# Moving one weight-half split per norm onto GpSimd, and reordering the norm, mixer-step and dense-opening work on ScalarE and VectorE

A Trainium2 kernel in raw Bass, reviewed for correctness before it was run.

## The reference

~~~python
import math
import jax, jax.numpy as jnp
from jax import lax
import numpy as np
D_MODEL = 1024
BATCH = 1
SEQ = 256
DEPTH = 2
N_HEADS = 8
HEAD_DIM = 64
V_HEAD_DIM = 2 * HEAD_DIM
ATTN_QK_W = N_HEADS * 2 * HEAD_DIM
ATTN_V_W = N_HEADS * V_HEAD_DIM
Q_BLOCK = 128
CONV_W = 1024
CONV_K = 3
NUM_BUCKETS = 32
MAX_DISTANCE = 128
FF_DENSE = 2816
N_EXPERTS = 8
TOP_K = 2
FF_EXPERT = 3584
RMS_EPS = 1e-6
IN_W = 2 * ATTN_QK_W + ATTN_V_W + 3 * CONV_W + 2 * D_MODEL
N_DENSE_LAYERS = (DEPTH + 1) // 2
N_MOE_LAYERS = DEPTH // 2
kernel_name = "hybrid_diffattn_shortconv_moe_trunk"
def lambda_init_fn(layer_idx):
    return 0.8 - 0.6 * math.exp(-0.3 * layer_idx)
def rmsnorm(x, g):
    xf = x.astype(jnp.float32)
    y = xf * lax.rsqrt(jnp.mean(xf * xf, axis=-1, keepdims=True) + RMS_EPS)
    return (y * g.astype(jnp.float32)).astype(x.dtype)
def t5_causal_bucket(dist):
    max_exact = NUM_BUCKETS // 2
    is_small = dist < max_exact
    d = jnp.maximum(dist, 1).astype(jnp.float32)
    large = max_exact + (jnp.log(d / max_exact) / math.log(MAX_DISTANCE / max_exact)
                         * (NUM_BUCKETS - max_exact)).astype(jnp.int32)
    large = jnp.minimum(large, NUM_BUCKETS - 1)
    return jnp.where(is_small, dist, large)
def diff_attention(q, k, v, bias_dist, lam, lam_init, subln_g):
    B, S = q.shape[0], q.shape[1]
    nblk = S // Q_BLOCK
    scale = HEAD_DIM ** -0.5
    qb = q.reshape(B, nblk, Q_BLOCK, N_HEADS, 2, HEAD_DIM).swapaxes(0, 1)
    kf = k.astype(jnp.float32)
    vf = v.astype(jnp.float32)
    kpos = jnp.arange(S, dtype=jnp.int32)
    g = subln_g.astype(jnp.float32) * (1.0 - lam_init)
    def one_block(args):
        blk, qblk = args
        qpos = blk * Q_BLOCK + jnp.arange(Q_BLOCK, dtype=jnp.int32)
        dist = qpos[:, None] - kpos[None, :]
        bias = bias_dist[:, jnp.maximum(dist, 0)]
        s = jnp.einsum('bqhmd,bkhmd->bhmqk', qblk.astype(jnp.float32) * scale, kf)
        s = s + bias[None, :, None]
        s = jnp.where(dist >= 0, s, -jnp.inf)
        p = jax.nn.softmax(s, axis=-1)
        w = p[:, :, 0] - lam * p[:, :, 1]
        o = jnp.einsum('bhqk,bkhe->bqhe', w, vf)
        o = o * lax.rsqrt(jnp.mean(o * o, axis=-1, keepdims=True) + RMS_EPS) * g
        return o
    out = lax.map(one_block, (jnp.arange(nblk, dtype=jnp.int32), qb))
    return out.swapaxes(0, 1).reshape(B, S, ATTN_V_W).astype(q.dtype)
def short_gated_conv(h, gate_b, gate_c, conv_w):
    u = gate_c * h
    up = jnp.pad(u, ((0, 0), (CONV_K - 1, 0), (0, 0)))
    S = h.shape[1]
    y = conv_w[0] * up[:, 0:S] + conv_w[1] * up[:, 1:S + 1] + conv_w[2] * up[:, 2:S + 2]
    return gate_b * y
def swiglu(h, w_gu, w_down):
    gu = h @ w_gu
    g, u = jnp.split(gu, 2, axis=-1)
    return (jax.nn.silu(g) * u) @ w_down
def moe_swiglu(h, router_w, w_gu, w_down):
    B, S, D = h.shape
    xf = h.reshape(B * S, D)
    logits = (xf @ router_w).astype(jnp.float32)
    top_v, top_i = lax.top_k(logits, TOP_K)
    gates = jax.nn.softmax(top_v, axis=-1)
    cw = jnp.sum(jax.nn.one_hot(top_i, N_EXPERTS, dtype=jnp.float32) * gates[..., None], axis=1)
    cw = cw.astype(h.dtype)
    out = jnp.zeros_like(xf)
    for e in range(N_EXPERTS):
        out = out + cw[:, e:e + 1] * swiglu(xf, w_gu[e], w_down[e])
    return out.reshape(B, S, D)
def setup_inputs(seed: int = 0) -> dict:
    key = jax.random.key(seed)
    ks = jax.random.split(key, 17)
    f32 = jnp.float32
    nrm = lambda k, shape, s: (jax.random.normal(k, shape, f32) * s)
    x = jax.random.normal(ks[0], (BATCH, SEQ, D_MODEL), f32)
    rel_bias = nrm(ks[1], (NUM_BUCKETS, N_HEADS), 0.5)
    mix_norm_g = 1.0 + nrm(ks[2], (DEPTH, D_MODEL), 0.02)
    w_in = nrm(ks[3], (DEPTH, D_MODEL, IN_W), D_MODEL ** -0.5)
    lam_qk = nrm(ks[4], (DEPTH, 4, HEAD_DIM), 0.1)
    subln_g = 1.0 + nrm(ks[5], (DEPTH, V_HEAD_DIM), 0.02)
    conv_w = nrm(ks[6], (DEPTH, CONV_K, CONV_W), CONV_K ** -0.5)
    w_o_attn = nrm(ks[7], (DEPTH, ATTN_V_W, D_MODEL), ATTN_V_W ** -0.5)
    w_o_conv = nrm(ks[8], (DEPTH, CONV_W, D_MODEL), CONV_W ** -0.5)
    w_o = nrm(ks[9], (DEPTH, D_MODEL, D_MODEL), D_MODEL ** -0.5)
    ffn_norm_g = 1.0 + nrm(ks[10], (DEPTH, D_MODEL), 0.02)
    dense_w_gate_up = nrm(ks[11], (N_DENSE_LAYERS, D_MODEL, 2 * FF_DENSE), D_MODEL ** -0.5)
    dense_w_down = nrm(ks[12], (N_DENSE_LAYERS, FF_DENSE, D_MODEL), FF_DENSE ** -0.5)
    router_w = nrm(ks[13], (N_MOE_LAYERS, D_MODEL, N_EXPERTS), D_MODEL ** -0.5)
    expert_w_gate_up = nrm(ks[14], (N_MOE_LAYERS, N_EXPERTS, D_MODEL, 2 * FF_EXPERT), D_MODEL ** -0.5)
    expert_w_down = nrm(ks[15], (N_MOE_LAYERS, N_EXPERTS, FF_EXPERT, D_MODEL), FF_EXPERT ** -0.5)
    final_norm_g = 1.0 + nrm(ks[16], (D_MODEL,), 0.02)
    return {"x": x, "rel_bias": rel_bias, "mix_norm_g": mix_norm_g, "w_in": w_in,
            "lam_qk": lam_qk, "subln_g": subln_g, "conv_w": conv_w,
            "w_o_attn": w_o_attn, "w_o_conv": w_o_conv, "w_o": w_o,
            "ffn_norm_g": ffn_norm_g, "dense_w_gate_up": dense_w_gate_up,
            "dense_w_down": dense_w_down, "router_w": router_w,
            "expert_w_gate_up": expert_w_gate_up, "expert_w_down": expert_w_down,
            "final_norm_g": final_norm_g}
def reference(x, rel_bias, mix_norm_g, w_in, lam_qk, subln_g, conv_w, w_o_attn, w_o_conv, w_o,
              ffn_norm_g, dense_w_gate_up, dense_w_down, router_w, expert_w_gate_up,
              expert_w_down, final_norm_g):
    B, S, D = x.shape
    dists = jnp.arange(S, dtype=jnp.int32)
    bias_dist = rel_bias.astype(jnp.float32)[t5_causal_bucket(dists)].T
    offs = np.cumsum([ATTN_QK_W, ATTN_QK_W, ATTN_V_W, CONV_W, CONV_W, CONV_W, D_MODEL]).tolist()
    for l in range(DEPTH):
        h = rmsnorm(x, mix_norm_g[l])
        z = h @ w_in[l]
        q, k, v, ch, cb, cc, ga, gc = jnp.split(z, offs, axis=-1)
        q = q.reshape(B, S, N_HEADS, 2, HEAD_DIM)
        k = k.reshape(B, S, N_HEADS, 2, HEAD_DIM)
        v = v.reshape(B, S, N_HEADS, V_HEAD_DIM)
        lq = lam_qk[l].astype(jnp.float32)
        lam_init = lambda_init_fn(l)
        lam = jnp.exp(jnp.sum(lq[0] * lq[1])) - jnp.exp(jnp.sum(lq[2] * lq[3])) + lam_init
        a = diff_attention(q, k, v, bias_dist, lam, lam_init, subln_g[l])
        c = short_gated_conv(ch, cb, cc, conv_w[l])
        merged = jax.nn.sigmoid(ga) * (a @ w_o_attn[l]) + jax.nn.sigmoid(gc) * (c @ w_o_conv[l])
        x = x + merged @ w_o[l]
        h = rmsnorm(x, ffn_norm_g[l])
        if l % 2 == 0:
            f = swiglu(h, dense_w_gate_up[l // 2], dense_w_down[l // 2])
        else:
            f = moe_swiglu(h, router_w[l // 2], expert_w_gate_up[l // 2], expert_w_down[l // 2])
        x = x + f
    return rmsnorm(x, final_norm_g)
_drawn_inputs = setup_inputs
def setup_inputs(seed=0):
    import zlib
    import numpy as np
    out = dict(_drawn_inputs(seed))
    spreads = {}
    factors = {}
    for name, (base, spread) in spreads.items():
        noise = np.random.default_rng([zlib.crc32(name.encode()), seed]).standard_normal(out[name].shape)
        drawn = base * np.exp(spread * noise) if base else spread * noise
        out[name] = __import__('jax').numpy.asarray(drawn.astype(out[name].dtype))
    for name, factor in factors.items():
        out[name] = (out[name] * factor).astype(out[name].dtype)
    return out
~~~

## The kernel before

This version passed the check below.

Parts that the change does not touch are left out, as marked.

~~~python
import math
from contextlib import ExitStack
import concourse.bass as bass
from concourse import mybir
P = 128
F32 = mybir.dt.float32
F32R = mybir.dt.float32r
I32 = mybir.dt.int32
ALU = mybir.AluOpType
ACT = mybir.ActivationFunctionType
AX = mybir.AxisListType.X
D = 1024
SEQ = 256
TT = SEQ // P
KC = D // P
HEADS = 8
HD = 64
NBUCKETS = 32
EPS = 1e-6
DEPTH = 2
FF = 2816
FE = 3584
EXPERTS = 8
CHUNK = 512
HALF = 2048
RAW = 6
SPLIT = 3
FFW = 256
FSTEPS = FF // FFW
MSTEPS = FE // CHUNK
SLOTS = 3
COLS = EXPERTS + SLOTS + 1
LINE = 384
BIG = 1e30
MIX_HALVES = 44
DENSE_HALVES = 3 * FSTEPS
BLOCK_HALVES = 6 * MSTEPS
CYCLES = BLOCK_HALVES // RAW
# ... lines 39 to 41 left out
UNIT = [("q", 0), ("k", 0), ("v", 0), ("q", 1), ("k", 1), ("v", 1), ("ch", 0), ("cc", 0), ("cb", 0),
        ("ch", 1), ("cc", 1), ("cb", 1), ("ga", 0), ("ga", 1), ("gc", 0), ("gc", 1),
        ("conv", 0), ("conv", 1), ("attn", 0), ("attn", 1), ("wo", 0), ("wo", 1)]
UNITS = len(UNIT)
W_IN_COL = {"q": 0, "k": D, "v": 2 * D, "ch": 3 * D, "cb": 4 * D, "cc": 5 * D, "ga": 6 * D, "gc": 7 * D}
S_CONV, S_ATTN, S_WO = (2 * UNIT.index((kind, 0)) for kind in ("conv", "attn", "wo"))
# ... lines 48 to 66 left out
JOBS = mixer_jobs()
JOB_BANKS = {"scores": (4, 5), "turn_w": (6,), "values": (7,), "turn_a": (7,),
             "turn_qk": (6, 7), "turn_u": (6, 7), "turn_b": (6, 7), "turn_m": (6, 7)}
TURNS_OF_ROWS = ("turn_qk", "turn_u", "turn_b")
# ... lines 71 to 80 left out
BANK_AT, JOB_BEFORE, BANK_USES, LAST_JOB = count_bank_uses()
ROW_UNITS = [("q", 0), ("k", 0), ("q", 1), ("k", 1), ("cb", 0), ("cb", 1)]
ACT_ROWS = {(layer, u): 2 * (6 * layer + i + 1) for layer in range(DEPTH) for i, u in enumerate(ROW_UNITS)}
NORM_AT = {0: 0, 1: MIX_HALVES, 2: MIX0[1], 3: MOE0}
NORM_BANK = {0: 0, 1: 4, 2: 0, 3: 4}
X_ADDS = {1: 4, 2: 8, 3: 12}
def lambda_init(layer):
    return 0.8 - 0.6 * math.exp(-0.3 * layer)
def build(nc, x, rel_bias, mix_norm_g, w_in, lam_qk, subln_g, conv_w, w_o_attn, w_o_conv, w_o,
          ffn_norm_g, dense_gu, dense_down, router_w, expert_gu, expert_down, final_norm_g,
          bucket_of, out):
    lines = nc.dram_tensor("bias_lines", (HEADS, P, LINE), F32, kind="Internal").ap()
    with ExitStack() as ctx:
        def sb(name, shape, dt=F32):
            return ctx.enter_context(nc.sbuf_tensor(name, shape, dt))
        def sem(name):
            return ctx.enter_context(nc.semaphore(name))
# ... lines 98 to 100 left out
        X = sb("X", [P, TT, D])
# ... lines 102 to 168 left out
        bank = [ctx.enter_context(nc.psum_tensor(f"bank{b}", [P, CHUNK], F32)) for b in range(8)]
# ... lines 170 to 233 left out
        col_ready, moe_step = sem("col_ready"), sem("moe_step")
        def load_half(sp, n, src, cyc=0):
            if n >= RAW:
                sp.wait_ge(lo_ready, n - RAW + 1 + RAW * cyc)
            dst = w_raw[:, n % RAW, :]
            sp.dma_start(dst.rearrange("p (a b) -> p a b", a=src.shape[1]), src).then_inc(landed[n % RAW], 16)
        def split_hi(act, n, cyc=0):
            act.wait_ge(landed[n % RAW], 16 * (n // RAW + 1) + 16 * cyc)
            if n >= SPLIT:
                act.wait_ge(half_used, n - SPLIT + 1 + RAW * cyc)
            act.activation(w_hi[:, n % SPLIT, :], w_raw[:, n % RAW, :], ACT.Copy).then_inc(hi_ready, 1)
        def split_lo(dve, n, cyc=0):
            dve.wait_ge(hi_ready, n + 1 + RAW * cyc)
            dve.tensor_tensor(w_lo[:, n % SPLIT, :], w_raw[:, n % RAW, :], w_hi[:, n % SPLIT, :],
                              ALU.subtract).then_inc(lo_ready, 1)
        def product(pe, dst, hi, lo, whi, wlo, first, last):
            pe.matmul(dst, hi, whi, start=first, stop=False, skip_group_check=True)
            pe.matmul(dst, hi, wlo, start=False, stop=False, skip_group_check=True)
            return pe.matmul(dst, lo, whi, start=False, stop=last, skip_group_check=True)
        def half_parts(n, rows_, c):
            a = w_hi[:, n % SPLIT, :].rearrange("p (k c) -> p k c", k=rows_)[:, c]
            b = w_lo[:, n % SPLIT, :].rearrange("p (k c) -> p k c", k=rows_)[:, c]
            return a, b
        def unit_out(eng, layer, u):
            kind, i = UNIT[u]
            if kind in ("q", "k", "cb"):
                eng.wait_ge(act_rows, ACT_ROWS[layer, (kind, i)])
            else:
                ready, per_layer = {"v": (v_ready, 4), "ch": (ch_ready, 4), "cc": (dve_rows, 4),
                                    "ga": (sig_ready, 8), "gc": (sig_ready, 8), "conv": (merged_conv, 4),
                                    "attn": (merged_attn, 4), "wo": (x_new, 8)}[kind]
                eng.wait_ge(ready, per_layer * layer + 2 * i + (6 if kind == "gc" else 2))
        def job_out(eng, layer, job):
            kind, i = job
            head, both = HEADS * layer + i, 2 * layer + i
            if kind == "scores":
                eng.wait_ge(biased, head + 1)
            elif kind == "turn_w":
                eng.wait_ge(wgtT_ready, head + 1)
            elif kind == "values":
                eng.wait_ge(o_out, head + 1)
            elif kind == "turn_a":
                eng.wait_ge(aT_lo_ready, head + 1)
            elif kind == "turn_qk":
                eng.wait_ge(qk_ready, 2 * (4 * layer + i) + 2)
            elif kind == "turn_u":
                eng.wait_ge(uT_ready, 2 * both + 2)
            elif kind == "turn_b":
                eng.wait_ge(c_ready, 2 * both + 2)
            else:
                eng.wait_ge(mT_lo_ready, 2 * both + 2)
        def job_in_bank(eng, layer, job, b):
            eng.wait_ge(bank_full[b], BANK_USES[b] * layer + BANK_AT[job, b])
        def rows_turned(eng, layer, s):
            past = [j for t in range(s) for j in JOBS[t] if j[0] in TURNS_OF_ROWS]
            if past:
                job_in_bank(eng, layer, past[-1], 7)
        def cols_of(w, c0, hf):
            return w.rearrange("(k p) n -> p k n", p=P)[:, 4 * hf:4 * hf + 4, c0:c0 + CHUNK]
        def mixer_source(layer, s):
# ... lines 294 to 304 left out
        def _(sp):
            for t in range(TT):
                sp.dma_start(X[:, t, :], x[0, P * t:P * t + P, :]).then_inc(x_in[t], 16)
            sp.dma_start(gain, mix_norm_g[0].partition_broadcast(P)).then_inc(gain_in, 16)
            load_half(sp, 0, mixer_source(0, 0))
# ... lines 310 to 320 left out
            for c0, j0, n in ((0, SEQ - 1, P), (P, SEQ - 1 - P, 2 * P)):
                sp.dma_start(bias[:, :, c0:c0 + n],
                             bass.AP(tensor=lines.tensor, offset=j0,
                                     ap=[[LINE - 1, P], [P * LINE, HEADS], [1, n]])).then_inc(bias_in, 16)
            for s in range(RAW + 2, MIX_HALVES):
                load_half(sp, s, mixer_source(0, s))
# ... lines 327 to 361 left out
            for t in range(TT):
                sp.wait_ge(hrow_ready, 2 * 4 + t + 1)
                sp.dma_start(out[0, P * t:P * t + P, :], hrow[:, t, :]).then_inc(out_sent, 16)
            sp.wait_ge(out_sent, 16 * TT)
        @block.gpsimd
        def _(pool):
# ... lines 368 to 376 left out
                      allow_small_or_imprecise_dtypes=True).then_inc(const_ready, 1)
            pool.affine_select(out=earlier[:, :, :], in_=ones[:, 0:EXPERTS * EXPERTS].rearrange("p (e j) -> p e j", e=EXPERTS),
                               compare_op=ALU.is_gt, fill=0.0, base=0,
                               pattern=[[1, EXPERTS], [-1, EXPERTS]], channel_multiplier=0).then_inc(const_ready, 1)
            count = [3]
            def chain(ins):
                count[0] += 1
                ins.then_inc(pool_step, 1)
                pool.wait_ge(pool_step, count[0])
            for i in range(SLOTS):
                chain(pool.memset(slot_no[:, i, :], float(i)))
            chain(pool.iota(src[:, 0, :], pattern=[[1, EXPERTS]], base=0, channel_multiplier=0,
                            allow_small_or_imprecise_dtypes=True))
            chain(pool.memset(seats[:, :, EXPERTS:COLS], 0.0))
            chain(pool.memset(ctl[:, :], 0.0))
            pool.wait_ge(gsub_ready, 1)
            v, t_, y = head_nw[0][:, :], head_nw[1][:, :], head_nwi[:, :].bitcast(F32)
            for head in range(DEPTH * HEADS):
                pool.wait_ge(o_ss, 2 * head + 2)
                chain(pool.tensor_scalar(v, head_ss[:, :], 1.0 / P, EPS, ALU.mult, ALU.add))
                chain(pool.tensor_scalar(head_nwi[:, :], v.bitcast(I32), -0.5, float(0x5F3759DF), ALU.mult, ALU.add))
                chain(pool.tensor_scalar(v, v, -0.5, None, ALU.mult))
                for _ in range(3):
                    chain(pool.tensor_tensor(t_, y, y, ALU.mult))
                    chain(pool.tensor_tensor(t_, t_, v, ALU.mult))
                    chain(pool.tensor_scalar(t_, t_, 1.5, None, ALU.add))
                    chain(pool.tensor_tensor(y, t_, y, ALU.mult))
                pool.wait_ge(o_out, head + 1)
                for t in range(TT):
                    pool.tensor_scalar(arow[:, t, :], arow[:, t, :], y[:, t:t + 1], None, ALU.mult).then_inc(scaled, 1)
                for t in range(TT):
                    pool.wait_ge(scaled, 2 * head + t + 1)
                    pool.tensor_tensor(arow[:, t, :], arow[:, t, :], gsub[:, head // HEADS, :],
                                       ALU.mult).then_inc(arow_ready, 1)
            for t in range(TT):
                pool.wait_ge(hr_hi_ready, t + 1)
                pool.tensor_tensor(hr_lo[:, t, :], hrow[:, t, :], hr_hi[:, t, :], ALU.subtract).then_inc(hr_lo_ready, 1)
            pool.wait_ge(places_out, 1)
            chain(pool.tensor_scalar(over[:, :], places[:, 2, :], float(P), None, ALU.is_gt))
            a, b = over, count_a
            for step in (1, 2, 4):
                chain(pool.tensor_copy(b[:, 0:step], a[:, 0:step]))
                chain(pool.tensor_tensor(b[:, step:EXPERTS], a[:, step:EXPERTS], a[:, 0:EXPERTS - step], ALU.add))
                a, b = b, (count_b if b is count_a else count_a)
# ... lines 421 to 443 left out
        def _(act):
            def bias_lines():
                for h in range(HEADS):
                    act.wait_ge(line_ps, h + 1)
                    act.activation(bias[:, h, :], bank[4 + h % 4][:, 0:LINE], ACT.Copy).then_inc(line_sb, 1)
                    if h == 0:
                        act.wait_ge(conv_ps, 1)
                        act.activation(convT[:, :, :, :].rearrange("p l w c -> p (l w c)"),
                                       bank[4][:, LINE:LINE + DEPTH * 3 * KC], ACT.Copy).then_inc(conv_sb, 1)
                    if h % 4 == 3:
                        act.wait_ge(line_sb, h + 1)
                        act.dma_start(lines[h - 3:h + 1].rearrange("h p j -> p h j"),
                                      bias[:, h - 3:h + 1, :]).then_inc(line_out, 16)
                act.wait_ge(lam_sums, 1)
                act.activation(lam4[:, :, :], lam4[:, :, :], ACT.Exp).then_inc(lam_exp, 1)
            def norm_sums(q):
                if q:
                    act.wait_ge(hrow_ready, 2 * q)
                for t in range(TT):
                    if q == 0:
                        act.wait_ge(x_in[t], 16)
                    else:
                        act.wait_ge(x_new, X_ADDS[q] - 2 * (TT - 1 - t))
                    if q or t:
                        act.wait_ge(ss_ready, 2 * q + t)
                    act.activation(part[:, :], X[:, t, :], ACT.Square,
                                   accum_out=ssq[:, t:t + 1]).then_inc(ss_ready, 1)
            def norm_hi(q, t):
                for g in range(2):
                    act.wait_ge(norm_ps, 4 * q + 2 * t + g + 1)
                    act.activation(k_tok(hT_hi)[:, 4 * g:4 * g + 4, P * t:P * t + P],
                                   bank_quads(NORM_BANK[q] + 2 * t + g), ACT.Copy).then_inc(hT_hi_ready, 1)
            def norm(q):
                norm_sums(q)
                if q == 0:
                    split_hi(act, 0)
                norm_hi(q, 0)
                split_hi(act, NORM_AT[q] + 1)
                norm_hi(q, 1)
            def next_gain(q, source):
                act.wait_ge(hrow_ready, 2 * q)
                act.wait_ge(cT_lo_ready, q + 1)
                act.dma_start(gain, source.partition_broadcast(P)).then_inc(gain_in, 16)
            def mixer(layer):
                n0 = MIX0[layer]
                for s in range(MIX_HALVES + 1):
                    if s < MIX_HALVES - 1:
# ... lines 491 to 493 left out
                        act.activation(rtr_hi[:, :], rtr[:, :], ACT.Copy).then_inc(rtr_hi_ready, 1)
                    if s == 2 and layer == 0:
                        bias_lines()
                    if s == 30 and layer == 0:
                        next_gain(1, ffn_norm_g[0])
                    if s == 30 and layer == 1:
                        next_gain(3, ffn_norm_g[1])
                        act.dma_start(rtr[:, :].rearrange("p (k e) -> p k e", e=EXPERTS),
                                      router_w[0].rearrange("(k p) e -> p k e", p=P)).then_inc(rtr_in, 16)
                    for u in range(UNITS):
                        if last_half(u) != s - 1:
                            continue
                        banks = [bank[2 * (u % 2) + t] for t in range(TT)]
                        kind, i = UNIT[u]
                        if kind in ("conv", "attn", "wo"):
                            continue
                        if kind != "cc":
                            act.wait_ge(half_used, n0 + s)
                        if kind in ("q", "k", "cb"):
                            rows_turned(act, layer, s)
                            for t in range(TT):
                                act.activation(tok_c(rows)[:, t], banks[t][:, :], ACT.Copy,
                                               scale=HD ** -0.5 if kind == "q" else 1.0).then_inc(act_rows, 1)
                        if kind == "v":
                            for t in range(TT):
                                act.activation(v_rows[:, t, CHUNK * i:CHUNK * (i + 1)], banks[t][:, :],
                                               ACT.Copy).then_inc(v_ready, 1)
                        if kind == "ch":
                            for t in range(TT):
                                act.activation(tok_c(part)[:, t], banks[t][:, :], ACT.Copy).then_inc(ch_ready, 1)
                        if kind == "ga":
                            if i:
# ... lines 526 to 528 left out
                        if kind == "gc":
                            if i == 0:
                                job_in_bank(act, layer, ("scores", HEADS - 1), 5)
                            for t in range(TT):
                                act.activation(sig_conv[:, t, CHUNK * i:CHUNK * (i + 1)], banks[t][:, :],
                                               ACT.Sigmoid).then_inc(sig_ready, 1)
                    for kind, i in JOBS[s - 1] if s else []:
                        def full(b):
                            job_in_bank(act, layer, (kind, i), b)
                        if kind == "scores":
                            act.wait_ge(biased, HEADS * layer + i + 1)
                            for t, c0, c1 in ((0, 0, P), (1, P, LINE)):
                                for m in range(2):
                                    act.activation(prob[:, m, c0:c1], prob[:, m, c0:c1], ACT.Exp,
                                                   bias=nmax[:, 2 * t + m:2 * t + m + 1],
                                                   accum_out=psum_row[:, 2 * t + m:2 * t + m + 1]).then_inc(exp_ready, 1)
                        if kind == "turn_w":
                            full(6)
                            if i or layer:
                                pl, ph = (layer, i - 1) if i else (layer - 1, HEADS - 1)
                                job_in_bank(act, pl, ("values", ph), 7)
                            act.activation(wgtT[:, :], bank[6][:, 0:LINE], ACT.Copy).then_inc(wgtT_ready, 1)
                        if kind == "values":
                            full(7)
                            if i or layer:
                                pl, ph = (layer, i - 1) if i else (layer - 1, HEADS - 1)
                                job_in_bank(act, pl, ("turn_a", ph), 7)
                            for t in range(TT):
                                act.activation(squares[:, t, :], bank[7][:, P * t:P * t + P], ACT.Square,
                                               accum_out=head_ss[:, t:t + 1]).then_inc(o_ss, 1)
                            act.activation(arow[:, :, :].rearrange("p t e -> p (t e)"), bank[7][:, 0:SEQ],
                                           ACT.Copy).then_inc(o_out, 1)
# ... lines 561 to 590 left out
            def dense():
                def silu(m):
                    for t in range(TT):
                        act.wait_ge(d_rows, 2 * m + 1)
                        act.activation(tok_c(part)[:, t, 0:FFW], bank[t][:, 0:FFW], ACT.Silu).then_inc(d_silu, 1)
                def turn_hi(m):
                    act.wait_ge(d_turn, m + 1)
                    act.activation(ffT_hi, bank[2][:, :], ACT.Copy).then_inc(d_hi, 1)
                n0 = DENSE0
                split_hi(act, n0 + 2)
                split_hi(act, n0 + 3)
                act.wait_ge(half_used, n0 + 2)
                silu(0)
                with act.Fori(0, (FSTEPS - 1) // 2) as it:
                    for i in range(2):
                        m = 2 * it + 1 + i
                        n = n0 + 2 + 3 * i
                        split_hi(act, n + 2, it)
                        turn_hi(m - 1)
                        split_hi(act, n + 3, it)
                        split_hi(act, n + 4, it)
                        act.wait_ge(half_used, n + 2 + RAW * it)
                        silu(m)
                turn_hi(FSTEPS - 1)
            def experts():
                act.wait_ge(hrow_ready, 8)
                for t in range(TT):
                    act.activation(hr_hi[:, t, :], hrow[:, t, :], ACT.Copy).then_inc(hr_hi_ready, 1)
                split_hi(act, MOE0 + 2)
                act.wait_ge(gap_ready, 1)
                act.activation(gap[:, :], gap[:, :], ACT.Exp).then_inc(gap_exp, 1)
                act.wait_ge(seats_ready, 1)
                act.activation(places[:, :, :].rearrange("p a e -> p (a e)"), bank[5][:, 0:3 * EXPERTS],
# ... lines 624 to 634 left out
                def silu(b, m):
                    act.wait_ge(e_rows, MSTEPS * b + m + 1)
                    act.activation(part[:, 0:CHUNK], bank[0][:, :], ACT.Silu).then_inc(e_silu, 1)
                def turn_hi(b, m):
                    act.wait_ge(e_turn, MSTEPS * b + m + 1)
                    act.activation(ffT_hi, bank[2][:, :], ACT.Copy).then_inc(e_hi, 1)
                def block(b, opening=False):
# ... lines 642 to 655 left out
                    with act.Fori(1, MSTEPS) as m:
# ... lines 657 to 659 left out
                        for i in range(7, 11):
                            split_hi(act, MOE0 + i, cm)
                        act.wait_ge(half_used, MOE0 + 8 + RAW * cm)
                        silu(b, m)
                        split_hi(act, MOE0 + 11, cm)
# ... lines 665 to 680 left out
            norm(1)
            act.wait_ge(hrow_ready, 4)
            act.dma_start(gain, mix_norm_g[1].partition_broadcast(P)).then_inc(gain_in, 16)
            dense()
            norm(2)
            mixer(1)
            norm(3)
            act.wait_ge(hrow_ready, 8)
            act.dma_start(gain, final_norm_g.partition_broadcast(P)).then_inc(gain_in, 16)
            blocks = experts()
            act.wait_ge(e_rows, MSTEPS * EXPERTS)
            for t in range(TT):
                act.wait_ge(x_add, 4 * blocks + 2 * (t + 1))
                act.activation(part[:, :], X[:, t, :], ACT.Square, accum_out=ssq[:, t:t + 1]).then_inc(ss_ready, 1)
                act.wait_ge(ss_ready, 8 + t + 1)
        @block.vector
        def _(dve):
# ... lines 698 to 702 left out
            def rsqrt_of(sums, scale, t_):
# ... lines 704 to 711 left out
                return y
            def norm_rows(q, t):
                dve.wait_ge(ss_ready, 2 * q + t + 1)
                y = rsqrt_of(ssq[:, t:t + 1], 1.0 / D, slice(t, t + 1))
                dve.wait_ge(gain_in, 16 * (q + 1))
                dve.scalar_tensor_tensor(out=hrow[:, t, :], in0=X[:, t, :], scalar=y, in1=gain,
                                         op0=ALU.mult, op1=ALU.mult).then_inc(hrow_ready, 1)
            def add_sums(q, t):
                if t == 0:
                    dve.wait_ge(sum_ps, q)
                else:
                    dve.wait_ge(half_used, NORM_AT[q])
                for hf in range(2):
                    b = 4 + 2 * t + hf if q == 2 else 2 * hf + t
                    cols = slice(CHUNK * hf, CHUNK * (hf + 1))
                    dve.tensor_tensor(X[:, t, cols], X[:, t, cols], bank[b][:, :], ALU.add).then_inc(x_new, 1)
            def norm(q):
                for t in range(TT):
                    if q:
                        add_sums(q, t)
                    norm_rows(q, t)
                if q == 0:
                    split_lo(dve, 0)
                norm_lo(q, 0)
                split_lo(dve, NORM_AT[q] + 1)
                norm_lo(q, 1)
            def norm_lo(q, t):
                for g in range(2):
                    dve.wait_ge(hT_hi_ready, 4 * q + 2 * t + g + 1)
                    dve.tensor_tensor(k_tok(hT_lo)[:, 4 * g:4 * g + 4, P * t:P * t + P],
                                      bank_quads(NORM_BANK[q] + 2 * t + g),
                                      k_tok(hT_hi)[:, 4 * g:4 * g + 4, P * t:P * t + P],
                                      ALU.subtract).then_inc(hT_lo_ready, 1)
            def mixer(layer):
                n0 = MIX0[layer]
                for s in range(MIX_HALVES + 1):
                    if s == 1 and layer == 0:
                        constants()
                    if s == 8 and layer == 0:
                        lambdas()
                    def full(b):
                        job_in_bank(dve, layer, (kind, i), b)
                    jobs = JOBS[s - 1] if s else []
                    for kind, i in jobs:
                        if kind == "scores":
                            for m in range(2):
                                full(4 + m)
                                if i == 0 and m == 0 and layer == 0:
                                    dve.wait_ge(bias_in, 16 * 2)
                                chain(dve.tensor_tensor(prob[:, m, :], bank[4 + m][:, 0:LINE], bias[:, i, :],
                                                        ALU.add))
                            chain(dve.tensor_reduce(nmax[:, 0:2], prob[:, :, 0:P], AX, ALU.max, negate=True))
                            dve.tensor_reduce(nmax[:, 2:4], prob[:, :, P:LINE], AX, ALU.max,
                                              negate=True).then_inc(biased, 1)
                    if s < MIX_HALVES - 1:
                        split_lo(dve, n0 + s + 2)
                    if s == 38 and layer == 1:
                        dve.wait_ge(rtr_hi_ready, 1)
                        dve.tensor_tensor(rtr_lo[:, :], rtr[:, :], rtr_hi[:, :],
                                          ALU.subtract).then_inc(rtr_lo_ready, 1)
                    for u in range(UNITS):
                        if last_half(u) != s - 1:
                            continue
                        banks = [bank[2 * (u % 2) + t] for t in range(TT)]
                        kind, i = UNIT[u]
# ... lines 777 to 779 left out
                        if kind in ("cc", "conv", "attn"):
                            dve.wait_ge(half_used, n0 + s)
                        if kind == "cc":
                            dve.wait_ge(ch_ready, 4 * layer + 2 * i + 2)
# ... lines 784 to 792 left out
                        if kind == "attn":
                            for t in range(TT):
                                dve.tensor_tensor(sig_attn[i][:, t], banks[t][:, :], sig_attn[i][:, t],
                                                  ALU.mult).then_inc(merged_attn, 1)
                            dve.wait_ge(merged_attn, 4 * layer + 2 * i + 2)
                            dve.wait_ge(merged_conv, 4 * layer + 2 * i + 2)
                            for t in range(TT):
                                dve.tensor_tensor(merged[:, t, cols], sig_attn[i][:, t], sig_conv[:, t, cols],
                                                  ALU.add).then_inc(merged_ready, 1)
                    for kind, i in jobs:
                        head = HEADS * layer + i
                        if kind == "scores":
                            dve.wait_ge(exp_ready, 4 * head + 4)
                            chain(dve.reciprocal(recip[:, :], psum_row[:, :]))
                            chain(dve.tensor_scalar(recip[:, 1:4:2], recip[:, 1:4:2], neg_lam[:, layer:layer + 1],
                                                    None, ALU.mult))
                            if head:
                                pl, ph = (layer, i - 1) if i else (layer - 1, HEADS - 1)
                                job_in_bank(dve, pl, ("turn_w", ph), 6)
# ... lines 812 to 816 left out
                            for t, c0, c1 in ((0, 0, P), (1, P, LINE)):
                                dve.scalar_tensor_tensor(out=wgt[:, c0:c1], in0=prob[:, 1, c0:c1],
                                                         scalar=recip[:, 2 * t + 1:2 * t + 2], in1=wgt[:, c0:c1],
                                                         op0=ALU.mult, op1=ALU.add).then_inc(wgt_ready, 1)
                            dve.wait_ge(wgt_ready, 2 * head + 2)
                        if kind == "turn_a":
                            dve.wait_ge(aT_hi_ready, head + 1)
                            dve.tensor_tensor(k_tok(aT_lo)[:, i, :], bank[7][:, 0:SEQ], k_tok(aT_hi)[:, i, :],
                                              ALU.subtract).then_inc(aT_lo_ready, 1)
                        if kind == "turn_u":
# ... lines 827 to 829 left out
                            for tap in (1, 0):
                                for c in range(4):
                                    w = convT[:, layer, tap, 4 * i + c:4 * i + c + 1]
                                    src = uT[:, c, tap:tap + SEQ]
                                    ins = dve.scalar_tensor_tensor(out=yTv[:, c, :], in0=src, scalar=w,
                                                                   in1=yTv[:, c, :], op0=ALU.mult, op1=ALU.add)
                                    ins.then_inc(dve_step if tap else yT_ready, 1)
                                if tap:
                                    count[0] += 4
# ... lines 839 to 846 left out
                            dve.tensor_tensor(k_tok(cT_lo)[:, 4 * i:4 * i + 4, :], yTv,
                                              k_tok(cT_hi)[:, 4 * i:4 * i + 4, :],
                                              ALU.subtract).then_inc(cT_lo_ready, 1)
                        if kind == "turn_m":
                            for t in range(TT):
                                dve.wait_ge(mT_hi_ready, 2 * (2 * layer + i) + t + 1)
                                dve.tensor_tensor(k_tok(hT_lo)[:, 4 * i:4 * i + 4, P * t:P * t + P], bank_quads(6 + t),
                                                  k_tok(hT_hi)[:, 4 * i:4 * i + 4, P * t:P * t + P],
                                                  ALU.subtract).then_inc(mT_lo_ready, 1)
            def dense():
                def gated(m):
                    for t in range(TT):
                        dve.wait_ge(d_silu, 2 * m + t + 1)
                        if t == 0:
                            dve.wait_ge(d_lo, m + 1)
                        dve.tensor_tensor(tok_c(rows)[:, t, 0:FFW], bank[t][:, FFW:2 * FFW], tok_c(part)[:, t, 0:FFW],
                                          ALU.mult).then_inc(d_rows, 1)
                def turn_lo(m):
                    dve.wait_ge(d_hi, m + 1)
                    dve.tensor_tensor(ffT_lo, bank[2][:, :], ffT_hi, ALU.subtract).then_inc(d_lo, 1)
                n0 = DENSE0
                split_lo(dve, n0 + 2)
                split_lo(dve, n0 + 3)
                gated(0)
                with dve.Fori(0, (FSTEPS - 1) // 2) as it:
                    for i in range(2):
                        m = 2 * it + 1 + i
                        n = n0 + 2 + 3 * i
                        split_lo(dve, n + 2, it)
                        turn_lo(m - 1)
                        split_lo(dve, n + 3, it)
                        split_lo(dve, n + 4, it)
                        gated(m)
# ... lines 880 to 927 left out
            def experts():
# ... lines 929 to 952 left out
                def add_scattered(b):
                    for i, bk in enumerate((6, 7, 3, 6)):
                        t, hf = i // 2, i % 2
                        dve.wait_ge(scatter_ps, 4 * b + i + 1)
                        dve.tensor_tensor(X[:, t, CHUNK * hf:CHUNK * (hf + 1)], X[:, t, CHUNK * hf:CHUNK * (hf + 1)],
                                          bank[bk][:, :], ALU.add).then_inc(x_add, 1)
                def gated(b, m):
                    dve.wait_ge(e_silu, MSTEPS * b + m + 1)
                    dve.wait_ge(e_lo, MSTEPS * b + m + 1)
                    dve.tensor_tensor(rows[:, 0:CHUNK], bank[1][:, :], part[:, 0:CHUNK], ALU.mult).then_inc(e_rows, 1)
                def turn_lo(b, m):
                    dve.wait_ge(e_hi, MSTEPS * b + m + 1)
# ... lines 965 to 1019 left out
            dve.wait_ge(relb_in, 16)
            dve.tensor_copy(relb_bc, relb[:, :].unsqueeze(2).to_broadcast([64, HEADS, P])).then_inc(relb_ready, 1)
            mixer(0)
            norm(1)
# ... lines 1024 to 1033 left out
        def _(pe):
            def bias_lines():
                n = DEPTH * 3 * KC
                pe.wait_ge(conv_in, 16)
                pe.transpose(bank[4][:, LINE:LINE + n], conv_rows[:, :], ident[0:n, 0:n]).then_inc(conv_ps, 1)
                pe.wait_ge(bucket_in, 16)
                pe.wait_ge(relb_ready, 1)
# ... lines 1041 to 1047 left out
            def norm_turn(q):
                for t in range(TT):
                    pe.wait_ge(hrow_ready, 2 * q + t + 1)
                    for g in range(2):
                        for c in range(4):
# ... lines 1053 to 1055 left out
            def mixer(layer):
                n0 = MIX0[layer]
                def half(s, tiles):
                    u, hf = unit_of(s)
                    hi, lo = {"conv": (k_tok(cT_hi), k_tok(cT_lo)),
                              "attn": (k_tok(aT_hi), k_tok(aT_lo))}.get(UNIT[u][0], (k_tok(hT_hi), k_tok(hT_lo)))
                    pe.wait_ge(lo_ready, n0 + s + 1)
                    for t in tiles:
                        for c in range(4):
# ... lines 1065 to 1069 left out
                for s in range(MIX_HALVES):
# ... lines 1071 to 1075 left out
                    if s == S_ATTN:
                        pe.wait_ge(aT_lo_ready, HEADS * (layer + 1))
                    if s in (S_WO, S_WO + 2):
                        pe.wait_ge(mT_lo_ready, 4 * layer + 2 * (hf + 1))
# ... lines 1080 to 1094 left out
                    for job in JOBS[s]:
                        kind, i = job
                        for b in JOB_BANKS[kind]:
# ... lines 1098 to 1101 left out
                            else:
                                pe.wait_ge(line_sb, HEADS)
                        head = HEADS * layer + i
                        if kind in ("turn_qk", "turn_u", "turn_b"):
# ... lines 1106 to 1123 left out
                        if kind == "scores":
                            pe.wait_ge(qk_ready, 8 * layer + (4 if i < 4 else 8))
                            for m in range(2):
                                r = slice(HD * m, HD * m + HD)
# ... lines 1128 to 1341 left out
_INS = ["x", "rel_bias", "mix_norm_g", "w_in", "lam_qk", "subln_g", "conv_w", "w_o_attn", "w_o_conv", "w_o",
        "ffn_norm_g", "dense_w_gate_up", "dense_w_down", "router_w", "expert_w_gate_up", "expert_w_down",
        "final_norm_g"]
def kernel(**inputs):
# ... lines 1346 to 1350 left out
    for name in _INS:
        arrays[f"in_{name}"] = np.ascontiguousarray(inputs[name])
        args.append(nc.dram_tensor(f"in_{name}", arrays[f"in_{name}"].shape, F32, kind="ExternalInput").ap())
    arrays["bucket_of"] = bucket_lines()
    args.append(nc.dram_tensor("bucket_of", arrays["bucket_of"].shape, F32, kind="ExternalInput").ap())
    out = nc.dram_tensor("out", (1, SEQ, D), F32, kind="ExternalOutput").ap()
# ... lines 1357 to 1359 left out
~~~

## The change

Around each of the four norms, VectorE is the busy engine. The low-part split of half `NORM_AT[q] + 1` is therefore given to GpSimd through `norm_split(q)`, and VectorE rejoins with a wait on `lo_ready`. For the later norms, the two token tiles are pipelined so that tile 0's transposes and splits run while tile 1 is summed. In the mixer, ScalarE runs the softmax exponentials ahead of the unit copies and VectorE issues its split later in the step. The dense opening runs the first SiLU and gating before the fourth split.

~~~diff
--- before.py
+++ after.py
@@ -241,11 +241,11 @@
             act.wait_ge(landed[n % RAW], 16 * (n // RAW + 1) + 16 * cyc)
             if n >= SPLIT:
                 act.wait_ge(half_used, n - SPLIT + 1 + RAW * cyc)
             act.activation(w_hi[:, n % SPLIT, :], w_raw[:, n % RAW, :], ACT.Copy).then_inc(hi_ready, 1)
-        def split_lo(dve, n, cyc=0):
-            dve.wait_ge(hi_ready, n + 1 + RAW * cyc)
-            dve.tensor_tensor(w_lo[:, n % SPLIT, :], w_raw[:, n % RAW, :], w_hi[:, n % SPLIT, :],
+        def split_lo(eng, n, cyc=0):
+            eng.wait_ge(hi_ready, n + 1 + RAW * cyc)
+            eng.tensor_tensor(w_lo[:, n % SPLIT, :], w_raw[:, n % RAW, :], w_hi[:, n % SPLIT, :],
                               ALU.subtract).then_inc(lo_ready, 1)
         def product(pe, dst, hi, lo, whi, wlo, first, last):
             pe.matmul(dst, hi, whi, start=first, stop=False, skip_group_check=True)
             pe.matmul(dst, hi, wlo, start=False, stop=False, skip_group_check=True)
@@ -382,17 +382,19 @@
             def chain(ins):
                 count[0] += 1
                 ins.then_inc(pool_step, 1)
                 pool.wait_ge(pool_step, count[0])
+            def norm_split(q):
+                split_lo(pool, NORM_AT[q] + 1)
+            norm_split(0)
             for i in range(SLOTS):
                 chain(pool.memset(slot_no[:, i, :], float(i)))
             chain(pool.iota(src[:, 0, :], pattern=[[1, EXPERTS]], base=0, channel_multiplier=0,
                             allow_small_or_imprecise_dtypes=True))
             chain(pool.memset(seats[:, :, EXPERTS:COLS], 0.0))
             chain(pool.memset(ctl[:, :], 0.0))
-            pool.wait_ge(gsub_ready, 1)
             v, t_, y = head_nw[0][:, :], head_nw[1][:, :], head_nwi[:, :].bitcast(F32)
-            for head in range(DEPTH * HEADS):
+            def head_norm(head):
                 pool.wait_ge(o_ss, 2 * head + 2)
                 chain(pool.tensor_scalar(v, head_ss[:, :], 1.0 / P, EPS, ALU.mult, ALU.add))
                 chain(pool.tensor_scalar(head_nwi[:, :], v.bitcast(I32), -0.5, float(0x5F3759DF), ALU.mult, ALU.add))
                 chain(pool.tensor_scalar(v, v, -0.5, None, ALU.mult))
@@ -407,8 +409,16 @@
                 for t in range(TT):
                     pool.wait_ge(scaled, 2 * head + t + 1)
                     pool.tensor_tensor(arow[:, t, :], arow[:, t, :], gsub[:, head // HEADS, :],
                                        ALU.mult).then_inc(arow_ready, 1)
+            for layer in range(DEPTH):
+                if layer:
+                    norm_split(2)
+                else:
+                    pool.wait_ge(gsub_ready, 1)
+                for h in range(HEADS):
+                    head_norm(HEADS * layer + h)
+                norm_split(2 * layer + 1)
             for t in range(TT):
                 pool.wait_ge(hr_hi_ready, t + 1)
                 pool.tensor_tensor(hr_lo[:, t, :], hrow[:, t, :], hr_hi[:, t, :], ALU.subtract).then_inc(hr_lo_ready, 1)
             pool.wait_ge(places_out, 1)
@@ -455,31 +465,35 @@
                         act.dma_start(lines[h - 3:h + 1].rearrange("h p j -> p h j"),
                                       bias[:, h - 3:h + 1, :]).then_inc(line_out, 16)
                 act.wait_ge(lam_sums, 1)
                 act.activation(lam4[:, :, :], lam4[:, :, :], ACT.Exp).then_inc(lam_exp, 1)
-            def norm_sums(q):
+            def norm_sums(q, t):
+                if q == 0:
+                    act.wait_ge(x_in[t], 16)
+                elif t == 0:
+                    act.wait_ge(hrow_ready, 2 * q)
                 if q:
-                    act.wait_ge(hrow_ready, 2 * q)
-                for t in range(TT):
-                    if q == 0:
-                        act.wait_ge(x_in[t], 16)
-                    else:
-                        act.wait_ge(x_new, X_ADDS[q] - 2 * (TT - 1 - t))
-                    if q or t:
-                        act.wait_ge(ss_ready, 2 * q + t)
-                    act.activation(part[:, :], X[:, t, :], ACT.Square,
-                                   accum_out=ssq[:, t:t + 1]).then_inc(ss_ready, 1)
+                    act.wait_ge(x_new, X_ADDS[q] - 2 * (TT - 1 - t))
+                if q or t:
+                    act.wait_ge(ss_ready, 2 * q + t)
+                act.activation(part[:, :], X[:, t, :], ACT.Square,
+                               accum_out=ssq[:, t:t + 1]).then_inc(ss_ready, 1)
             def norm_hi(q, t):
                 for g in range(2):
                     act.wait_ge(norm_ps, 4 * q + 2 * t + g + 1)
                     act.activation(k_tok(hT_hi)[:, 4 * g:4 * g + 4, P * t:P * t + P],
                                    bank_quads(NORM_BANK[q] + 2 * t + g), ACT.Copy).then_inc(hT_hi_ready, 1)
             def norm(q):
-                norm_sums(q)
+                norm_sums(q, 0)
                 if q == 0:
+                    norm_sums(q, 1)
                     split_hi(act, 0)
-                norm_hi(q, 0)
-                split_hi(act, NORM_AT[q] + 1)
+                    norm_hi(q, 0)
+                    split_hi(act, 1)
+                else:
+                    split_hi(act, NORM_AT[q] + 1)
+                    norm_hi(q, 0)
+                    norm_sums(q, 1)
                 norm_hi(q, 1)
             def next_gain(q, source):
                 act.wait_ge(hrow_ready, 2 * q)
                 act.wait_ge(cT_lo_ready, q + 1)
@@ -499,8 +513,16 @@
                     if s == 30 and layer == 1:
                         next_gain(3, ffn_norm_g[1])
                         act.dma_start(rtr[:, :].rearrange("p (k e) -> p k e", e=EXPERTS),
                                       router_w[0].rearrange("(k p) e -> p k e", p=P)).then_inc(rtr_in, 16)
+                    for kind, i in JOBS[s - 1] if s else []:
+                        if kind == "scores":
+                            act.wait_ge(biased, HEADS * layer + i + 1)
+                            for t, c0, c1 in ((0, 0, P), (1, P, LINE)):
+                                for m in range(2):
+                                    act.activation(prob[:, m, c0:c1], prob[:, m, c0:c1], ACT.Exp,
+                                                   bias=nmax[:, 2 * t + m:2 * t + m + 1],
+                                                   accum_out=psum_row[:, 2 * t + m:2 * t + m + 1]).then_inc(exp_ready, 1)
                     for u in range(UNITS):
                         if last_half(u) != s - 1:
                             continue
                         banks = [bank[2 * (u % 2) + t] for t in range(TT)]
@@ -534,15 +556,8 @@
                                                ACT.Sigmoid).then_inc(sig_ready, 1)
                     for kind, i in JOBS[s - 1] if s else []:
                         def full(b):
                             job_in_bank(act, layer, (kind, i), b)
-                        if kind == "scores":
-                            act.wait_ge(biased, HEADS * layer + i + 1)
-                            for t, c0, c1 in ((0, 0, P), (1, P, LINE)):
-                                for m in range(2):
-                                    act.activation(prob[:, m, c0:c1], prob[:, m, c0:c1], ACT.Exp,
-                                                   bias=nmax[:, 2 * t + m:2 * t + m + 1],
-                                                   accum_out=psum_row[:, 2 * t + m:2 * t + m + 1]).then_inc(exp_ready, 1)
                         if kind == "turn_w":
                             full(6)
                             if i or layer:
                                 pl, ph = (layer, i - 1) if i else (layer - 1, HEADS - 1)
@@ -597,11 +612,11 @@
                     act.wait_ge(d_turn, m + 1)
                     act.activation(ffT_hi, bank[2][:, :], ACT.Copy).then_inc(d_hi, 1)
                 n0 = DENSE0
                 split_hi(act, n0 + 2)
-                split_hi(act, n0 + 3)
                 act.wait_ge(half_used, n0 + 2)
                 silu(0)
+                split_hi(act, n0 + 3)
                 with act.Fori(0, (FSTEPS - 1) // 2) as it:
                     for i in range(2):
                         m = 2 * it + 1 + i
                         n = n0 + 2 + 3 * i
@@ -724,25 +739,28 @@
                 for hf in range(2):
                     b = 4 + 2 * t + hf if q == 2 else 2 * hf + t
                     cols = slice(CHUNK * hf, CHUNK * (hf + 1))
                     dve.tensor_tensor(X[:, t, cols], X[:, t, cols], bank[b][:, :], ALU.add).then_inc(x_new, 1)
-            def norm(q):
-                for t in range(TT):
-                    if q:
-                        add_sums(q, t)
-                    norm_rows(q, t)
-                if q == 0:
-                    split_lo(dve, 0)
-                norm_lo(q, 0)
-                split_lo(dve, NORM_AT[q] + 1)
-                norm_lo(q, 1)
             def norm_lo(q, t):
                 for g in range(2):
                     dve.wait_ge(hT_hi_ready, 4 * q + 2 * t + g + 1)
                     dve.tensor_tensor(k_tok(hT_lo)[:, 4 * g:4 * g + 4, P * t:P * t + P],
                                       bank_quads(NORM_BANK[q] + 2 * t + g),
                                       k_tok(hT_hi)[:, 4 * g:4 * g + 4, P * t:P * t + P],
                                       ALU.subtract).then_inc(hT_lo_ready, 1)
+            def norm(q):
+                if q:
+                    add_sums(q, 0)
+                norm_rows(q, 0)
+                if q:
+                    add_sums(q, 1)
+                    norm_lo(q, 0)
+                norm_rows(q, 1)
+                if q == 0:
+                    split_lo(dve, 0)
+                    norm_lo(q, 0)
+                norm_lo(q, 1)
+                dve.wait_ge(lo_ready, NORM_AT[q] + 2)
             def mixer(layer):
                 n0 = MIX0[layer]
                 for s in range(MIX_HALVES + 1):
                     if s == 1 and layer == 0:
@@ -762,10 +780,12 @@
                                                         ALU.add))
                             chain(dve.tensor_reduce(nmax[:, 0:2], prob[:, :, 0:P], AX, ALU.max, negate=True))
                             dve.tensor_reduce(nmax[:, 2:4], prob[:, :, P:LINE], AX, ALU.max,
                                               negate=True).then_inc(biased, 1)
-                    if s < MIX_HALVES - 1:
-                        split_lo(dve, n0 + s + 2)
+                    scores_step = any(kind == "scores" for kind, _ in jobs)
+                    def split_next():
+                        if s < MIX_HALVES - 1:
+                            split_lo(dve, n0 + s + 2)
                     if s == 38 and layer == 1:
                         dve.wait_ge(rtr_hi_ready, 1)
                         dve.tensor_tensor(rtr_lo[:, :], rtr[:, :], rtr_hi[:, :],
                                           ALU.subtract).then_inc(rtr_lo_ready, 1)
@@ -798,8 +818,10 @@
                             dve.wait_ge(merged_conv, 4 * layer + 2 * i + 2)
                             for t in range(TT):
                                 dve.tensor_tensor(merged[:, t, cols], sig_attn[i][:, t], sig_conv[:, t, cols],
                                                   ALU.add).then_inc(merged_ready, 1)
+                    if not scores_step:
+                        split_next()
                     for kind, i in jobs:
                         head = HEADS * layer + i
                         if kind == "scores":
                             dve.wait_ge(exp_ready, 4 * head + 4)
@@ -852,8 +874,10 @@
                                 dve.wait_ge(mT_hi_ready, 2 * (2 * layer + i) + t + 1)
                                 dve.tensor_tensor(k_tok(hT_lo)[:, 4 * i:4 * i + 4, P * t:P * t + P], bank_quads(6 + t),
                                                   k_tok(hT_hi)[:, 4 * i:4 * i + 4, P * t:P * t + P],
                                                   ALU.subtract).then_inc(mT_lo_ready, 1)
+                    if scores_step:
+                        split_next()
             def dense():
                 def gated(m):
                     for t in range(TT):
                         dve.wait_ge(d_silu, 2 * m + t + 1)
@@ -865,10 +889,10 @@
                     dve.wait_ge(d_hi, m + 1)
                     dve.tensor_tensor(ffT_lo, bank[2][:, :], ffT_hi, ALU.subtract).then_inc(d_lo, 1)
                 n0 = DENSE0
                 split_lo(dve, n0 + 2)
+                gated(0)
                 split_lo(dve, n0 + 3)
-                gated(0)
                 with dve.Fori(0, (FSTEPS - 1) // 2) as it:
                     for i in range(2):
                         m = 2 * it + 1 + i
                         n = n0 + 2 + 3 * i
~~~

## The check

The check is the build for the chip, then a run in the instruction-level simulator with its race detector on. The run must end, and the outputs must be finite and agree with the reference within bounds. The ways it can end:

A. it passes
B. a data race: two accesses to the same memory (SBUF, PSUM or DRAM) that nothing orders, a PSUM bank conflict among them
C. a semaphore race: a wait that different increments can meet, or an increment or clear that is not ordered with a wait and can change what the wait sees
D. deadlock or hang: instructions wait on each other for ever, whether the build finds the cycle, the simulator stops, or the run times out
E. NaN or inf turns up in an output or on the way
F. wrong values: finite, but they differ from the reference by more than the check allows
G. a read of memory that was never written or still holds another tile's data, or an access out of bounds
H. the build refuses the kernel: no space, an operand or instruction that the hardware rules do not allow, or a check of the builder such as low-precision accumulation
I. the chip stops the program with an error

## The review, before the run

**`lo_ready` with two producers (greatest risk).** Before the change, every `split_lo` ran on VectorE, so the k-th increment always meant half k-1. Now GpSimd also increments it, for halves `NORM_AT[q] + 1`. Each count keeps its meaning only if VectorE's increment for `NORM_AT[q]` precedes GpSimd's, and GpSimd's precedes VectorE's next one.

- *GpSimd before VectorE's next split:* `dve.wait_ge(lo_ready, NORM_AT[q] + 2)` ends every `norm(q)`. Closed.
- *VectorE before GpSimd, q = 1, 2, 3:* the halves are 45, 78 and 122. GpSimd waits for `hi_ready` at `NORM_AT[q] + 2`. ScalarE's `split_hi` for that half follows `norm_sums(q, 0)`, which waits on `x_new`. `add_sums(q, 0)` raises `x_new` only after VectorE's `split_lo` of 44, 77 or 121, at mixer step 42 or in the last dense trip. Closed.
- *VectorE before GpSimd, q = 0:* GpSimd's `split_lo(pool, 1)` waits only for `hi_ready >= 2`.
  - ScalarE's order is both squares, `split_hi(act, 0)`, `norm_hi(0, 0)`, `split_hi(act, 1)`.
  - `norm_hi(0, 0)` needs `norm_ps >= 2`, so PE needs `hrow_ready >= 1`, which is VectorE's `norm_rows(0, 0)`.
  - VectorE still has `norm_rows(0, 1)` and then `split_lo(dve, 0)` to run. Nothing on GpSimd's path waits for that split.
  - `split_hi(act, 1)` has no `half_used` wait, because 1 < `SPLIT`.
  - The first two increments of `lo_ready` therefore come from two unordered engines.

The waits at threshold 1 are exposed. `load_half(sp, 6, ...)` does `sp.wait_ge(lo_ready, 1)` and then overwrites `w_raw` slot 0, which `split_lo(dve, 0)` reads. GpSimd's increment for half 1 can meet that wait. PE's `pe.wait_ge(lo_ready, n0 + s + 1)` for half 0 has the same threshold. It may be covered by an `hT_lo_ready` wait in hidden lines, since `norm_lo(0, 0)` follows `split_lo(dve, 0)`. Nothing comparable is visible for SP.

In likely timing VectorE wins, since half 1 lands later and GpSimd is slower per element. Values would then be right, but a checker of ordering should object.

**`w_hi`, `w_lo`, `w_raw` otherwise.** GpSimd writes `w_lo[n % 3]` after `hi_ready`, which carries ScalarE's `half_used` wait. Slots are free.

**Norm pipelining, q >= 1.**
- VectorE's `norm_lo(q, 0)` waits for `hT_hi_ready`, fed from `hrow_ready` 2q+1, already raised. There is no cycle.
- ScalarE's second square waits for `x_new` at `X_ADDS[q]`, raised before `norm_lo(q, 0)`.
- `part` and `ssq` are still guarded by `ss_ready`, and `hrow_ready` 2q is checked at t = 0.
- Sum banks and transpose banks are disjoint (0-3 against 4-7).

**GpSimd order.** The splits stand at 0, after head 7, before head 8 and after head 15, matching the four norms. `pool_step` counting is untouched. The constants shown with `const_ready` precede GpSimd's first wait on another engine.

**Mixer reorder.** ScalarE waits for `biased` before its unit copies. VectorE raises `biased` before its own units, so this holds unless one `JOBS` entry chains a turn into a dependent scores job. VectorE's late split covers half s+2, while PE needs only up to half s-1 for the job awaited. The wait on the previous head's `turn_w` should refer to an earlier step. `mixer_jobs` is hidden, so a small deadlock chance remains.

**Dense opening.** `silu(0)` needs `half_used` 46 and `gated(0)` needs `d_silu`. Neither needs half 47. Later counts are unchanged.

**Legality and numerics.** The GpSimd subtract has the same form as the existing `hr_lo` subtract and uses SBUF only. The arithmetic is unchanged and there are no new unwritten reads.

The place that deserves least trust is the q = 0 handover of `lo_ready`, between `norm_split(0)` and `split_lo(dve, 0)`.

Chances: A 0.24, B 0.07, C 0.59, D 0.06, E 0.005, F 0.01, G 0.01, H 0.01, I 0.005.

Forecast: C.

## The result

The version failed with a semaphore race.

~~~text
SemaphoreRace: Pool (I-625) increments semaphore 119:lo_ready from 1 to 2 and is not ordered after SP (I-67)'s wait for it >= 1, which can be met by DVE (I-2671) (incremented it to 1) and also by this update: on hardware the wait may pass after either.
~~~

## The repair

A later version passed the same check. Against the failing version:

~~~diff
--- before.py
+++ after.py
@@ -378,18 +378,19 @@
             pool.affine_select(out=earlier[:, :, :], in_=ones[:, 0:EXPERTS * EXPERTS].rearrange("p (e j) -> p e j", e=EXPERTS),
                                compare_op=ALU.is_gt, fill=0.0, base=0,
                                pattern=[[1, EXPERTS], [-1, EXPERTS]], channel_multiplier=0).then_inc(const_ready, 1)
             count = [3]
             def chain(ins):
                 count[0] += 1
                 ins.then_inc(pool_step, 1)
                 pool.wait_ge(pool_step, count[0])
             def norm_split(q):
+                pool.wait_ge(lo_ready, NORM_AT[q] + 1)
                 split_lo(pool, NORM_AT[q] + 1)
             norm_split(0)
             for i in range(SLOTS):
                 chain(pool.memset(slot_no[:, i, :], float(i)))
             chain(pool.iota(src[:, 0, :], pattern=[[1, EXPERTS]], base=0, channel_multiplier=0,
                             allow_small_or_imprecise_dtypes=True))
             chain(pool.memset(seats[:, :, EXPERTS:COLS], 0.0))
             chain(pool.memset(ctl[:, :], 0.0))
             v, t_, y = head_nw[0][:, :], head_nw[1][:, :], head_nwi[:, :].bitcast(F32)
~~~

## Why

`lo_ready` is a counter, and its waits read it as "halves 0 to k-1 have their low part". That holds only if increments come in half order. Before the change one engine, VectorE, made them all in program order. The change gave half `NORM_AT[q] + 1` to GpSimd through `split_lo(pool, NORM_AT[q] + 1)`, which for q = 0 is half 1. VectorE kept half 0 with `split_lo(dve, 0)`.

One side of the handover was closed. `dve.wait_ge(lo_ready, NORM_AT[q] + 2)` keeps VectorE's half 2 behind both earlier increments. The other side was open, because the only wait that `norm_split` put before GpSimd's subtract was `eng.wait_ge(hi_ready, n + 1 + RAW * cyc)`, that is `hi_ready >= 2`.

What raises `hi_ready` to 2 is all on ScalarE: `split_hi(act, 0)`, `norm_hi(0, 0)`, then `split_hi(act, 1)`. `norm_hi(q, t)` waits on `norm_ps`. PE's `norm_turn` feeds that from `hrow_ready`, which needs VectorE's `norm_rows(0, 0)`. VectorE's `norm_rows(0, 1)` and `split_lo(dve, 0)` come after that point, and nothing on the visible path to GpSimd waits for them. Half 1 has no `half_used` wait either, since 1 < `SPLIT`. So the two increments can arrive in either order.

The wait in the message fits `load_half`. `sp.wait_ge(lo_ready, n - RAW + 1 + RAW * cyc)` has threshold 1 only for n = 6, cyc = 0. It guards the reload of `w_raw` slot 6 % 6 = 0, which VectorE's half-0 subtract reads. In the simulated run VectorE made the count 1 and GpSimd made it 2. GpSimd's increment was not ordered after SP's wait and could also have met it. That is what the tool reports.

The repair adds `pool.wait_ge(lo_ready, NORM_AT[q] + 1)` in front of GpSimd's split. For q = 0, GpSimd waits for a count of 1. Only VectorE's half-0 split can supply it, because GpSimd's own first increment comes after this wait and VectorE cannot pass to half 2 before the count is 2. GpSimd's increment then always follows VectorE's, and a passed `>= 1` means half 0 is done. This is a real ordering edge; it does not merely silence the check.

The edge adds no cycle. VectorE's path to `split_lo(dve, 0)` needs the norm rows and `hi_ready >= 1`, not half 1 from GpSimd. The repaired version passed.

For q = 1, 2, 3 the new line only states an order that already held. The thresholds are 45, 78 and 122. ScalarE's `split_hi` of those halves sits behind `norm_sums(q, 0)`, which waits for `x_new`. `add_sums(q, 0)` raises `x_new` after VectorE's split of half 44, 77 or 121. That is traced from the code; a repair limited to q = 0 was not run.

The norm pipelining for q >= 1, the earlier exponentials, the moved `split_next` and the dense opening have nothing to do with the fault. The repair leaves them all as they were, and the check passes.

The evidence does not settle whether PE's wait for half 0, also at threshold 1 if `MIX0[0]` is 0, was exposed. A hidden `hT_lo_ready` wait may cover it, and the tool stopped at SP's wait.

## On a chip

Yes in principle: if GpSimd finished half 1 before VectorE finished half 0, SP could start loading half 6 over `w_raw` slot 0 while VectorE still had to read it, and `w_lo` for half 0 could be wrong with no error raised. This rests on the code and on the Trainium skill's "Trainium Architecture — The Big Picture", which says the engines run in parallel and synchronize only through semaphores. Whether real timing ever gives that order is not shown; in the simulated run VectorE came first.

## The review in hindsight

The review was right in letter, in place and in the wait concerned. The deciding step was to ask, for each of the four norms separately, what puts VectorE's increment for `NORM_AT[q]` before GpSimd's. For q = 1, 2, 3 the chain through `x_new` closed it. For q = 0 the trace ended with "Nothing on GpSimd's path waits for that split."

It then looked for a wait that either increment could satisfy and found `load_half(sp, 6, ...)` with threshold 1, which matches the SP wait in the message. It also judged that VectorE would win in likely timing, which agrees with the tool's "DVE (I-2671) (incremented it to 1)". That is why it put a semaphore race far above wrong values.

There is no real flaw in the argument. It left the PE wait open for want of the hidden lines, and the result does not settle that either.

## What to carry to other kernels

When one increment of a counting semaphore moves to another engine, and its waits read each count k as "the first k steps are done", check the handover in both directions: the new producer's increment must be ordered after the old producer's last one, and the old producer's next increment after the new one's, by a direct wait or a traced chain of waits. A wait on a different semaphore, such as the one for the input data, does not by itself order two increments; trace whether the chain behind it passes through the other producer's increment. Do the check for every use of a shared helper, because here three of the four norms were ordered by other waits and only the first was not.
